# A change to a kernel

A Trainium2 kernel in Tile. Each change is traced through the code before it is run; then its result is given, and at the end why.

## The inputs

From the reference program:

~~~python
D_MODEL = 1024
BATCH = 1
SEQ = 512
DEPTH = 2
N_MIXERS = 2
RMS_EPS = 1e-6
GM_CHUNK = 128
GM_WIDTH = 2 * D_MODEL
GM_GROUPS = 8
GM_GROUP_DIM = GM_WIDTH // GM_GROUPS
RET_QK_DIM = 256
RET_HEADS = D_MODEL // RET_QK_DIM
RET_V_DIM = 2 * D_MODEL // RET_HEADS
RET_CHUNK = 128
ROPE_BASE = 10000.0
D_FF = 4 * D_MODEL
N_A = (DEPTH + 1) // 2
N_B = DEPTH // 2
kernel_name = "hybrid_gmlp_retention_trunk"
_drawn_inputs = setup_inputs
def setup_inputs(seed: int = 0) -> dict:
    key = jax.random.key(seed)
    ks = jax.random.split(key, 16)
    f32 = jnp.float32
    nrm = lambda k, shape, scale: jax.random.normal(k, shape, f32) * scale
    return {
        "x": nrm(ks[0], (BATCH, SEQ, D_MODEL), 1.0),
        "norm_mix_g": 1.0 + nrm(ks[1], (DEPTH, D_MODEL), 0.02),
        "norm_ffn_g": 1.0 + nrm(ks[2], (DEPTH, D_MODEL), 0.02),
        "a_w_in": nrm(ks[3], (N_A, D_MODEL, 2 * GM_WIDTH), D_MODEL ** -0.5),
        "a_b_in": nrm(ks[4], (N_A, 2 * GM_WIDTH), 0.02),
        "a_v_norm_g": 1.0 + nrm(ks[5], (N_A, GM_WIDTH), 0.02),
        "a_w_s": nrm(ks[6], (N_A, GM_GROUPS, GM_CHUNK, GM_CHUNK), GM_CHUNK ** -0.5),
        "a_b_s": 1.0 + nrm(ks[7], (N_A, GM_GROUPS, GM_CHUNK), 0.02),
        "a_w_out": nrm(ks[8], (N_A, GM_WIDTH, D_MODEL), GM_WIDTH ** -0.5),
        "b_w_in": nrm(ks[9], (N_B, D_MODEL, 2 * RET_HEADS * (RET_QK_DIM + RET_V_DIM)), D_MODEL ** -0.5),
        "b_head_norm_g": 1.0 + nrm(ks[10], (N_B, RET_HEADS * RET_V_DIM), 0.02),
        "b_w_out": nrm(ks[11], (N_B, RET_HEADS * RET_V_DIM, D_MODEL), (RET_HEADS * RET_V_DIM) ** -0.5),
        "mlp_w1": nrm(ks[12], (DEPTH, D_MODEL, D_FF), D_MODEL ** -0.5),
        "mlp_w2": nrm(ks[13], (DEPTH, D_FF, D_MODEL), D_FF ** -0.5),
        "final_norm_g": 1.0 + nrm(ks[14], (D_MODEL,), 0.02),
    }
def setup_inputs(seed=0):
    import zlib
    import numpy as np
    out = dict(_drawn_inputs(seed))
    spreads = {}
    factors = {'a_b_in': 2.947,
     'a_v_norm_g': 16.573,
     'a_b_s': 18.127,
     'b_head_norm_g': 147.601,
     'final_norm_g': 23.462,
     'norm_ffn_g': 4.578}
    for name, (base, spread) in spreads.items():
        noise = np.random.default_rng([zlib.crc32(name.encode()), seed]).standard_normal(out[name].shape)
        drawn = base * np.exp(spread * noise) if base else spread * noise
        out[name] = __import__('jax').numpy.asarray(drawn.astype(out[name].dtype))
    for name, factor in factors.items():
        out[name] = (out[name] * factor).astype(out[name].dtype)
    return out
~~~

## The kernel

This version passes the check below. Parts that the changes do not touch are left out, as marked.

~~~python
from contextlib import ExitStack
import numpy as np
import concourse.bass as bass
import concourse.tile as tile
from concourse import mybir
from concourse.masks import make_identity
from concourse._compat import with_exitstack
F32 = mybir.dt.float32
F32R = mybir.dt.float32r
I32 = mybir.dt.int32
AF = mybir.ActivationFunctionType
ALU = mybir.AluOpType
PSUM = bass.MemoryType.PSUM
P = 128
T = 512
D = 1024
KD = D // P
NT = T // P
FF = 4096
GW = 2048
H = 4
DK = 256
DV = 512
EPS = 1e-6
GELU_C = 0.7978845608028654
GELU_K = 0.044715
class Raw:
    def __init__(self, src, parts=1, adds=(), over=None):
# ... lines 29 to 37 stand in the diff
        raw = Raw(w[rows[0] : rows[1], c : c + 256].rearrange("(k p) n -> p k n", p=P))
        for i in range(2):
            out.append(Piece(raw, (slice(None), slice(None), slice(i * P, (i + 1) * P)), [P, 8, P]))
    return out
def pieces_t(w, rows, cols, parts=1):
    out = []
    for r in range(rows[0], rows[1], 512):
        raw = Raw(w[r : r + 512, cols[0] : cols[1]].rearrange("(k p) n -> p k n", p=P), parts)
        for i in range(2):
            out.append(Piece(raw, (slice(None), slice(2 * i, 2 * i + 2), slice(None)), [P, 2, 512]))
    return out
def pieces_o(w, rows, cols):
    out = []
    for c in range(cols[0], cols[1], 512):
        raw = Raw(w[rows[0] : rows[1], c : c + 512].rearrange("(k p) n -> p k n", p=P))
        for i in range(2):
            out.append(Piece(raw, (slice(None), slice(None), slice(i * 256, (i + 1) * 256)), [P, 4, 256]))
    return out
@with_exitstack
def trunk(ctx, tc, x, norm_mix_g, norm_ffn_g, a_w_in, a_b_in, a_v_norm_g, a_w_s, a_b_s, a_w_out,
          b_w_in, b_head_norm_g, b_w_out, mlp_w1, mlp_w2, final_norm_g, trig, decay, out):
    nc = tc.nc
# ... lines 60 to 66 stand in the diff
    ahead = {"raws": 2}
    def big(shape, dt, name):
        return bigp.tile(shape, dt, tag="big", name=name)
    def tmp(name, tag, bufs=2):
        return work.tile([P, T], F32, tag=tag, name=name, bufs=bufs)
    def zt(name):
        return tmp(name, "z", 4)
    def z2t(name):
        return tmp(name, "z2", 4)
    def acc(name):
        return psum.tile([P, 512], F32, tag="acc", name=name, bufs=6)
    def mis(name):
        return psum.tile([P, 512], F32, tag="mis", name=name, bufs=2)
    def f32(ap):
        return ap.bitcast(F32)
    ident = keep.tile([P, P], F32, name="ident")
    onesr = keep.tile([P, P], F32R, name="onesr")
    rows = keep.tile([P, P], F32, name="rows")
    rows2 = keep.tile([16, P], F32, name="rows2")
    gT = keep.tile([P, 80], F32, name="gT")
    wide = keep.tile([P, D], F32, name="wide")
    rbc, r2bc = wide[:, 0:T], wide[:, T:D]
    r4 = keep.tile([P, NT], F32, name="r4")
    rh4 = keep.tile([P, NT], F32, name="rh4")
    vgh = keep.tile([P, 16], F32, name="vgh")
    ssqv = keep.tile([P, NT, 4], F32, name="ssqv")
    rs4 = keep.tile([P, NT], F32, name="rs4")
    r2 = keep.tile([P, NT], F32, name="r2")
    ssf = keep.tile([P, NT, 2], F32, name="ssf")
    ms0 = keep.tile([P, NT], F32, name="ms0")
# ... lines 97 to 104 stand in the diff
        norm_mix_g.rearrange("l (k p) -> (l k) p", p=P),
        norm_ffn_g.rearrange("l (k p) -> (l k) p", p=P),
        a_v_norm_g.rearrange("l (k p) -> (l k) p", p=P),
        b_head_norm_g.rearrange("l (k p) -> (l k) p", p=P),
        a_b_in[0:1, 0:GW].rearrange("l (k p) -> (l k) p", p=P),
    ]
    nc.scalar.dma_start(out=rows2, in_=vecs[0])
    nc.scalar.copy(out=onesr, in_=rows)
    MIX, FFN, VG, HG, BU = 0, 16, 32, 48, 64
    order, steps, raws, pending = [], [], [], []
    pos = {"raw": 0, "piece": 0, "low": 0, "done": 0}
    def load_part(r):
        if r.tile is None:
            r.tile = big([P] + list(r.src.shape[1:]), F32, f"raw{raws.index(r)}")
        s = r.src.shape[1] // r.parts
        i = r.done
        nc.sync.dma_start(out=r.tile[:, i * s : (i + 1) * s, :], in_=r.src[:, i * s : (i + 1) * s, :])
        r.done += 1
    def load_raws(upto):
        while pos["raw"] < min(upto, len(raws)):
            r = raws[pos["raw"]]
            if r.over is not None:
                if r.over.split < 2:
                    return
                r.tile, r.done = r.over.tile, r.parts
            while r.done < r.parts:
                load_part(r)
            for src in r.adds:
                nc.gpsimd.dma_start(out=r.tile, in_=src, accum_op=ALU.add)
            pos["raw"] += 1
    def prep_tiles(i):
        p = order[i]
        p.hi = wts.tile(p.shape, F32R, tag="wH", name=f"wH{i}", bufs=4)
        p.lo = wts.tile(p.shape, F32R, tag="wL", name=f"wL{i}", bufs=3)
    def prep(upto, low=None):
# ... lines 140 to 155 stand in the diff
    def advance():
        for g in list(pending):
            if next(g, "end") == "end":
                pending.remove(g)
    def flush():
        while pending:
            advance()
    def refill():
        n = pos["done"]
        prep(n + (LOOK if n >= 4 else 1), n + (LOOK - 1 if n >= 4 else 1))
# ... lines 166 to 173 stand in the diff
    def mm3(ps, ah, al, bh, bl, start, stop, resumed=False):
        for i, (a, b) in enumerate(((ah, bh), (ah, bl), (al, bh))):
            nc.tensor.matmul(ps, lhsT=a, rhs=b, start=start and i == 0, stop=stop and i == 2, skip_group_check=resumed)
    state = {}
# ... lines 178 to 184 stand in the diff
    def squares(k, gcol):
        if k == 0:
            state["ssq"] = tmp(f"ssq{gcol}", "ssq", 1)
            nc.scalar.activation(state["ssq"], xT[k], AF.Square)
        else:
            sq = tmp(f"sq{gcol}_{k}", "sq")
            nc.scalar.activation(sq, xT[k], AF.Square)
            nc.gpsimd.tensor_tensor(out=state["ssq"], in0=state["ssq"], in1=sq, op=ALU.add)
    def rsqrt(dst, a, n, name):
        y, t = [work.tile([P, n], F32, tag=f"rs{i}_{n}", name=f"{name}_{i}", bufs=2) for i in range(2)]
        nc.vector.tensor_scalar(out=t.bitcast(I32), in0=a.bitcast(I32), scalar1=1, scalar2=None, op0=ALU.logical_shift_right)
        nc.vector.tensor_scalar(out=y.bitcast(I32), in0=t.bitcast(I32), scalar1=-1.0, scalar2=float(0x5F3759DF - (1 << 31)), op0=ALU.mult, op1=ALU.add)
        for i in range(3):
            nc.vector.tensor_mul(t, y, y)
            nc.vector.scalar_tensor_tensor(out=t, in0=t, scalar=0.5, in1=a, op0=ALU.mult, op1=ALU.mult)
            nc.vector.scalar_tensor_tensor(out=dst if i == 2 else y, in0=t, scalar=1.5, in1=y, op0=ALU.subtract, op1=ALU.mult)
# ... lines 201 to 205 left out
    def split(src, name, low=nc.vector):
        tag = "uz" if src.shape[1] == T else "small"
        hi, lo = [work.tile(list(src.shape), F32R, tag=tag, name=f"{name}_{i}", bufs=2) for i in range(2)]
        nc.scalar.copy(out=hi, in_=src)
        low.tensor_tensor(out=lo, in0=src, in1=f32(hi), op=ALU.subtract)
        return hi, lo
    def stats(ssq, dst, scale, name):
        hi, lo = split(ssq, f"st_{name}", nc.gpsimd)
        yield
        ps = mis(f"st_{name}")
        nc.tensor.matmul(ps, lhsT=onesr, rhs=hi, start=True, stop=False)
        nc.tensor.matmul(ps, lhsT=onesr, rhs=lo, start=False, stop=True)
        own = tmp(f"own_{name}", "uz")
# ... lines 219 to 226 left out
        for part in split(src, f"sp_{name}"):
# ... lines 228 to 231 left out
        ps = mis(f"bc_{name}")
        nc.tensor.matmul(ps, lhsT=onesr, rhs=d[0], start=True, stop=False)
        nc.tensor.matmul(ps, lhsT=onesr, rhs=d[1], start=False, stop=True)
        nc.scalar.copy(out=dst, in_=ps)
# ... lines 236 to 244 left out
    def mm_o(p, t, ps, bH, bL):
        ts = slice(t * P, (t + 1) * P)
        for k in range(4):
            mm3(ps, p.hi[:, k, ts], p.lo[:, k, ts], bH[:, k, :], bL[:, k, :], k == 0, k == 3)
    def feat(p, bufs, evac, name, behind=None, bank=acc):
        def run(p):
            ps = bank(name)
            mm_f(p, ps, *bufs(), range(8), 7)
            advance()
            refill()
            if behind:
                behind()
            launch(evac(ps))
        step(run, p)
    def feat_late(p, q, evacs, name):
        def run(p, q):
            pa, pb = acc(f"{name}a"), acc(f"{name}b")
            flush()
            for r, ps in ((p, pa), (q, pb)):
                mm_f(r, ps, hH, hL, range(7), 7)
            for r, ps in ((p, pa), (q, pb)):
                mm_f(r, ps, hH, hL, [7], 7)
            advance()
            refill()
            launch(evacs[0](pa))
            launch(evacs[1](pb))
        step(run, p, q)
    def tokens(plist, bufs, evac, name, behind=None, last=None):
        accs = {}
        behind = behind or {}
        def one(i):
            def run(p):
                if i == 0:
                    for n in range(NT):
                        accs[n] = acc(f"{name}_{n}")
                aH, aL = bufs()
                for n in range(NT):
                    s = slice(n * P, (n + 1) * P)
                    for k in range(2):
                        kk = 2 * i + k
                        mm3(accs[n], aH[kk][:, s], aL[kk][:, s], p.hi[:, k, :], p.lo[:, k, :], kk == 0, kk == 7)
                advance()
                refill()
                if i in behind:
                    behind[i]()
                if i == 3:
                    for n in range(NT):
                        launch(evac(n, accs[n]))
            return run
        for i, p in enumerate(plist[:2] if last else plist):
            step(one(i), p)
        if last:
            step(lambda *ps: last(bufs, accs, evac, *ps), *plist[2:])
    def hs():
        return hH, hL
    win = a_w_in[0]
    v_raw, gu, yH, yL, bx = {}, {}, {}, {}, {}
    xr2 = [big([P, 2, NT, 256], F32, f"xr{b}") for b in range(2)]
    xb = x.rearrange("o (n p) d -> p (o n) d", p=P)
    def load_x(b, h=None):
        s = slice(0, 256) if h is None else slice(h * P, (h + 1) * P)
        nc.sync.dma_start(out=xr2[b // 2][:, b % 2, :, s], in_=xb[:, :, b * 256 + s.start : b * 256 + s.stop])
    def load_a():
        bx["v"] = big([P, GW], F32, "bvb")
        nc.sync.dma_start(out=bx["v"], in_=a_b_in[0, GW : 2 * GW].partition_broadcast(P))
        bx["ws"] = big([P, 2, 8, P], F32, "ws")
        nc.sync.dma_start(out=bx["ws"][:, 0], in_=a_w_s[0].rearrange("g t s -> t g s"))
    def columns(src, lo, hi):
        n = hi - lo
        ps = mis(f"g_t{lo}")
        nc.tensor.transpose(ps[:, 0:n], src[0:n, :], ident[0:n, 0:n])
        nc.vector.tensor_copy(gT[:, lo:hi], ps[:, 0:n])
    def x_chunk(k, first=None):
        ps = (mis, acc)[k // 2 % 2](f"xt{k}")
# ... lines 319 to 324 stand in the diff
            first[1]()
            nc.vector.scalar_tensor_tensor(out=hL[k], in0=ps, scalar=g, in1=f32(hH[k]), op0=ALU.mult, op1=ALU.subtract)
            nc.scalar.copy(out=xT[k], in_=ps)
        else:
            nc.scalar.copy(out=xT[k], in_=ps)
            norm_split(k, MIX)
    def ws_prep():
        w = bx["ws"]
        for i in range(2):
            ps = mis(f"wst{i}")
            for g in range(4):
                nc.tensor.transpose(ps[:, g * P : (g + 1) * P], w[:, 0, 4 * i + g, :], ident)
            nc.scalar.copy(out=w[:, 1, 4 * i : 4 * i + 4, :], in_=ps.rearrange("p (g t) -> p g t", t=P))
# ... lines 338 to 340 left out
        nc.gpsimd.tensor_scalar(out=bsh, in0=bsh, scalar1=0.5, scalar2=None, op0=ALU.mult)
        nc.gpsimd.tensor_scalar(out=vgh, in0=gT[:, VG : VG + 16], scalar1=0.5, scalar2=None, op0=ALU.mult)
    def gelu2(dst, z, z2):
        nc.vector.scalar_tensor_tensor(out=z2, in0=z2, scalar=1.0 / GELU_K, in1=z, op0=ALU.add, op1=ALU.mult)
        nc.scalar.activation(z2, z2, AF.Tanh, scale=GELU_C * GELU_K)
        yield
        nc.vector.scalar_tensor_tensor(out=dst, in0=z2, scalar=1.0, in1=z, op0=ALU.add, op1=ALU.mult)
    def evac_v(j):
        def ev(n, ps):
            if n == 0:
                v_raw[j] = big([P, NT, 512], F32, f"v{j}")
            z, z2 = zt(f"vz{j}_{n}"), z2t(f"vs{j}_{n}")
            nc.vector.scalar_tensor_tensor(out=z, in0=ps, scalar=r4[:, n : n + 1], in1=bx["v"][:, j * 512 : (j + 1) * 512], op0=ALU.mult, op1=ALU.add)
            nc.scalar.activation(z2, z, AF.Square)
            yield
            yield from gelu2(v_raw[j][:, n, :], z, z2)
            nc.scalar.activation(z2, v_raw[j][:, n, :], AF.Square, accum_out=ssqv[:, n, j : j + 1])
        return ev
# ... lines 359 to 370 left out
    def evac_u(f):
        def ev(ps):
            j, c = f // 4, f % 4
            if c == 0:
                gu[j] = big([P, 4, T], F32, f"gu{j}")
            z, z2 = zt(f"uz{f}"), z2t(f"us{f}")
            nc.vector.tensor_mul(z, ps, rbc)
            nc.scalar.activation(z, z, AF.Identity, bias=gT[:, BU + f : BU + f + 1])
            nc.scalar.activation(z2, z, AF.Square)
            yield
            yield from gelu2(gu[j][:, c, :], z, z2)
        return ev
    def gate(f):
        j, c, g = f // 4, f % 4, f // 2
        ps = mis(f"sg{f}")
        for n in range(NT):
            nc.tensor.matmul(ps[:, n * P : (n + 1) * P], lhsT=v_raw[j][:, n, c * P : (c + 1) * P], rhs=bx["ws"][:, 1, g, :], start=True, stop=True)
        def gen():
            if c == 0:
                yH[j] = big([P, 4, T], F32R, f"yH{j}")
                yL[j] = big([P, 4, T], F32R, f"yL{j}")
            s = zt(f"sg{f}")
            nc.vector.scalar_tensor_tensor(
# ... lines 394 to 397 left out
                op0=ALU.mult,
                op1=ALU.add,
            )
            nc.gpsimd.tensor_tensor(out=s, in0=s, in1=gu[j][:, c, :], op=ALU.mult)
            yield
            nc.scalar.copy(out=yH[j][:, c, :], in_=s)
            yield
            nc.vector.tensor_sub(out=yL[j][:, c, :], in0=s, in1=f32(yH[j][:, c, :]))
        launch(gen())
    def evac_x(gcol=None, scaled=False):
        def ev(i, ps):
            if scaled:
                t = tmp(f"xs{i}", "uz")
                nc.vector.tensor_mul(t, ps, r2bc)
                nc.vector.tensor_add(xT[i], xT[i], t)
            else:
                nc.vector.tensor_add(xT[i], xT[i], ps)
# ... lines 415 to 428 stand in the diff
                    if behind:
                        behind()
                ev(2 * i + t, ps)
        step(run, p)
    def nxt(g, times=1):
        return lambda: [next(g, None) for _ in range(times)]
    nrm = norm("mix0")
    vl = [pieces_t(win, (0, D), (GW + 512 * j, GW + 512 * (j + 1)), parts=4 if j == 0 else 1) for j in range(4)]
    accs0 = {}
    def two_chunks(i):
        prep(i + 2)
        for k in (2 * i + 2, 2 * i + 3):
            x_chunk(k)
        for k in (2 * i, 2 * i + 1):
            squares(k, MIX)
    def v0(i):
        def run(p):
            if i == 0:
                for n in range(NT):
                    accs0[n] = acc(f"v0_{n}")
            if i in (1, 2):
                two_chunks(i)
            for k in range(2):
# ... lines 452 to 454 left out
                if i == 3:
                    prep(5 + k)
                    if k == 0:
                        squares(6, MIX)
                        squares(7, MIX)
                    next(nrm)
                wh, wl = p.hi[:, k, :], p.lo[:, k, :]
# ... lines 462 to 501 left out
    do(advance)
    for i in range(4):
        O(1, i, 8 + i)
        if i == 2:
            do(lambda: v_scale(3))
# ... lines 507 to 510 left out
    do(flush)
    for i in range(4):
        O(3, i)
    aH, aL = {}, {}
    def evac_a(q, i):
        def ev(ps):
            b = 2 * q + i // 4
            if i % 4 == 0:
                aH[b] = big([P, 4, T], F32R, f"aH{q}_{i}")
                aL[b] = big([P, 4, T], F32R, f"aL{q}_{i}")
            h, l = aH[b][:, i % 4, :], aL[b][:, i % 4, :]
            r, s = zt(f"r{i}"), z2t(f"rr{i}")
            nc.scalar.activation(r, ps, AF.Relu)
            nc.scalar.activation(s, r, AF.Square)
            nc.vector.tensor_mul(h, r, r)
            yield
            nc.vector.tensor_sub(out=l, in0=s, in1=f32(h))
        return ev
    def acts(q):
# ... lines 530 to 563 stand in the diff
    tab, qk, vv, pp, oo, gt = {}, {}, {}, {}, {}, {}
    POFF = [0, 512, 896, 1152]
    def load_b():
        tab["t"] = big([P, 4, T], F32, "trg")
        nc.sync.dma_start(out=tab["t"][:, 0:2, :], in_=trig)
        tab["d"] = big([P, H, T], F32, "dec")
        nc.sync.dma_start(out=tab["d"], in_=decay)
    def trig_scaled():
        for i in range(2):
            nc.vector.tensor_mul(tab["t"][:, 2 + i, :], tab["t"][:, i, :], rbc)
    def rope(h, which, pa, pb):
        cos, sin = tab["t"][:, 2, :], tab["t"][:, 3, :]
        if which == 0:
            qk[h] = (big([P, 4, T], F32R, f"qkH{h}"), big([P, 4, T], F32R, f"qkL{h}"))
        m = [zt(f"m{h}{which}{i}") for i in range(4)]
# ... lines 579 to 582 left out
        nc.gpsimd.tensor_tensor(out=m[0], in0=m[0], in1=m[1], op=ALU.subtract)
        nc.gpsimd.tensor_tensor(out=m[2], in0=m[2], in1=m[3], op=ALU.add)
        yield
        for i, mm in ((0, m[0]), (1, m[2])):
            hi, lo = qk[h][0][:, 2 * which + i, :], qk[h][1][:, 2 * which + i, :]
            nc.scalar.copy(out=hi, in_=mm)
            nc.vector.tensor_sub(out=lo, in0=mm, in1=f32(hi))
    def qk_unit(h, behind=None):
        behind = behind or {}
        for which in range(2):
            c0 = (QW, KW)[which] + h * DK
            pl = pieces_f(bw, (0, D), (c0, c0 + DK))
            got = []
            def evac(ps, which=which, got=got):
                got.append(ps)
                return rope(h, which, *got) if len(got) == 2 else iter(())
            for i in range(2):
                feat(pl[i], hs, evac, f"qk{h}{which}{i}", behind.get(2 * which + i))
    def evac_vv(h):
        def ev(n, ps):
            if n == 0:
                vv[h] = (big([P, NT, DV], F32R, f"vvH{h}"), big([P, NT, DV], F32R, f"vvL{h}"))
            hi, lo = vv[h][0][:, n, :], vv[h][1][:, n, :]
            nc.scalar.activation(hi, ps, AF.Copy, scale=r4[:, n : n + 1])
            nc.vector.scalar_tensor_tensor(out=lo, in0=ps, scalar=r4[:, n : n + 1], in1=f32(hi), op0=ALU.mult, op1=ALU.subtract)
            return iter(())
        return ev
    def scores(h, j):
# ... lines 611 to 614 left out
        ps = mis(f"sc{h}{j}")
# ... lines 616 to 618 left out
        def gen():
            pm = tmp(f"pm{h}{j}", "sq")
            hi, lo = pp[h][0][:, POFF[j] : POFF[j] + n], pp[h][1][:, POFF[j] : POFF[j] + n]
# ... lines 622 to 626 left out
    def av(h, c):
# ... lines 628 to 630 left out
        ph, pl = pp[h]
        ps = mis(f"av{h}{c}")
# ... lines 633 to 666 left out
    def evac_g(h, c):
        def ev(ps):
            if c == 0:
                gt[h] = big([P, 4, T], F32, f"gt{h}")
            z, s = zt(f"gz{h}{c}"), z2t(f"gs{h}{c}")
            nc.vector.tensor_mul(z, ps, rbc)
            nc.scalar.activation(s, z, AF.Sigmoid)
            yield
            nc.vector.tensor_mul(gt[h][:, c, :], z, s)
        return ev
    def v_unit(h, behind=None):
        tokens(pieces_t(bw, (0, D), (VW + h * DV, VW + (h + 1) * DV)), hs, evac_vv(h), f"vv{h}", behind)
    def g_unit(h, behind):
        pl = pieces_f(bw, (0, D), (GWT + h * DV, GWT + (h + 1) * DV))
        for i in range(4):
            feat(pl[i], hs, evac_g(h, i), f"g{h}_{i}", behind.get(i))
    def o_unit(h, gcol=None, behind=None):
        behind = behind or {}
        pl = pieces_o(b_w_out[0], (h * DV, (h + 1) * DV), (0, D))
# ... lines 686 to 701 left out
    o_unit(0, behind=finish_head(1))
# ... lines 703 to 712 left out
        ps = mis(f"tt{c}{n}")
        for k in range(4):
            nc.tensor.transpose(ps[:, k * P : (k + 1) * P], xT[4 * c + k][:, n * P : (n + 1) * P], ident)
        nc.scalar.copy(out=xtok[c][:, n, :], in_=ps)
    nrm_f1 = norm("ffn1")
    def s2():
        next(nrm_f1, None)
        nc.vector.tensor_mul(r2, r4, r4)
    def evac_last(q, c):
        def ev(n, ps):
            xv = xtok[c][:, n, :]
            nc.vector.scalar_tensor_tensor(out=xv, in0=ps, scalar=r2[:, n : n + 1], in1=xv, op0=ALU.mult, op1=ALU.add)
            if q == 3:
                nc.scalar.activation(tmp(f"fsq{c}{n}", "sq"), xv, AF.Square, accum_out=ssf[:, n, c : c + 1])
                if c == 0:
                    nc.vector.tensor_scalar(out=ms0[:, n : n + 1], in0=ssf[:, n, 0:1], scalar1=1.0 / D, scalar2=EPS, op0=ALU.mult, op1=ALU.add)
                nc.gpsimd.tensor_tensor(out=xv, in0=xv, in1=wide[:, 512 * c : 512 * (c + 1)], op=ALU.mult)
            return iter(())
# ... lines 731 to 752 left out
    def ends(bufs, accs, evac, *ps):
        aH, aL = bufs()
# ... lines 755 to 777 left out
    def evac_n(q, i):
        def ev(ps):
            b = 2 * q + i // 4
            if i % 4 == 0:
                aF[b] = big([P, 4, T], F32, f"aF{q}_{i}")
            a = aF[b][:, i % 4, :]
            if "rbc" in state:
                r = zt(f"r{i}")
                nc.vector.scalar_tensor_tensor(out=r, in0=ps, scalar=0.0, in1=rbc, op0=ALU.max, op1=ALU.mult)
                nc.scalar.activation(a, r, AF.Square)
                return
            nc.scalar.activation(a, ps, AF.Relu)
            while "rbc" not in state:
                yield
            nc.vector.tensor_mul(a, a, rbc)
            nc.scalar.activation(a, a, AF.Square)
            yield
        return ev
    def seven(q):
        w = mlp_w2[1]
        def part(i, j):
            r, c = 1024 * q + 512 * i, 512 * j
            return w[r : r + 512, c : c + 512].rearrange("(k p) n -> p k n", p=P)
        t1 = Raw(part(0, 0), adds=[part(0, 1)])
        t2 = Raw(part(1, 1), adds=[part(1, 1)], over=t1)
        t4 = Raw(part(1, 0), adds=[part(1, 0)], over=t2)
        wraws = [Raw(part(0, 0)), t1, Raw(part(1, 0)), t2, Raw(part(1, 1)), Raw(part(0, 1), adds=[part(1, 1)]), t4]
        pl = [[Piece(r, (slice(None), slice(2 * i, 2 * i + 2), slice(None)), [P, 2, 512]) for i in range(2)] for r in wraws]
        lo_t, hi_t = slice(0, T // 2), slice(T // 2, T)
        sums, parts, banks = {}, {}, {}
        def block(h, ts, c):
            return aF[2 * q + h][:, 2 * c : 2 * c + 2, ts]
        def half(v):
            return v.rearrange("p (k t) -> p k t", t=T // 2)
        def make(s):
            def src(c):
# ... lines 814 to 828 left out
            for c in range(2):
                v = src(c)
                hi, lo = sp[:, 0, 2 * c : 2 * c + 2, :], sp[:, 1, 2 * c : 2 * c + 2, :]
# ... lines 832 to 836 left out
        def one(s, i):
            def run(p):
                bk = BANK[s]
                if i == 0 and s in FIRST:
                    banks[bk] = [acc(f"sm{q}{bk}{t}") for t in range(2)]
                sp = parts[s]
                for t in range(2):
                    ts = slice(t * P, (t + 1) * P)
                    for k in range(2):
                        kk = 2 * i + k
                        mm3(banks[bk][t], sp[:, 0, kk, ts], sp[:, 1, kk, ts], p.hi[:, k, :], p.lo[:, k, :], s in FIRST and kk == 0, kk == 3, True)
                advance()
                refill()
                if i == 0 and s < 6:
                    make(s + 1)
                if i == 1:
                    (m, n), op = OUT[s]
                    for t in range(2):
                        xv = xtok[n][:, 2 * m + t, :]
                        nc.vector.tensor_tensor(out=xv, in0=xv, in1=banks[bk][t], op=op)
            return run
        return (lambda: make(0)), [lambda s=s: [step(one(s, i), pl[s][i]) for i in range(2)] for s in range(7)]
    def got_rbc():
        next(nrm_f1, None)
        state["rbc"] = True
    tt = {2: [(0, 0), (0, 1)], 3: [(0, 2)], 4: [(0, 3)], 5: [(1, 0)], 6: [(1, 1)], 7: [(1, 2), (1, 3)]}
    norms = {2: nxt(nrm_f1), 3: s2, 4: nxt(nrm_f1), 5: got_rbc}
    def behind_up0(i):
        for a in tt.get(i, []):
            to_tokens(*a)
        if i in norms:
            norms[i]()
    def load_gain():
        nc.sync.dma_start(out=wide, in_=final_norm_g.partition_broadcast(P))
        nc.vector.tensor_scalar_mul(wide, wide, 0.125)
    pl = pieces_f(mlp_w1[1], (0, D), (0, 1024))
    do(lambda: ahead.update(raws=4))
    feat_late(pl[0], pl[1], (evac_n(0, 0), evac_n(0, 1)), "up10")
    for i in range(2, 8):
        feat(pl[i], hs, evac_n(0, i), f"up10_{i}", lambda i=i: behind_up0(i))
    for q in range(3):
        pl = pieces_f(mlp_w1[1], (0, D), (1024 * (q + 1), 1024 * (q + 2)))
        first, products = seven(q)
        do(first)
        for i in range(8):
            feat(pl[i], hs, evac_n(q + 1, i) if q < 2 else evac_a(3, i), f"up1{q + 1}_{i}", bank=mis)
            if i < 7:
                products[i]()
    do(load_gain)
    down_t(3)
    for h in range(2):
        load_x(0, h)
        load_part(raws[0])
    load_x(1)
    load_part(raws[0])
    load_part(raws[0])
    load_x(2)
    load_raws(2)
    load_x(3)
    for i in range(1, 5):
        nc.sync.dma_start(out=rows[(i - 1) * 16 : i * 16, :], in_=vecs[i])
    load_a()
    warm = mis("warm")
    for _ in range(5):
        nc.tensor.matmul(warm[:, 0:P], lhsT=ident, rhs=ident, start=True, stop=True)
    columns(rows2, 0, 16)
# ... lines 903 to 910 stand in the diff
        pos["done"] += len(ps)
        fn(*ps)
        refill()
        if pos["done"] >= 100 and not loaded_b:
            load_b()
            loaded_b = True
    flush()
_INS = ["x", "norm_mix_g", "norm_ffn_g", "a_w_in", "a_b_in", "a_v_norm_g", "a_w_s", "a_b_s", "a_w_out",
        "b_w_in", "b_head_norm_g", "b_w_out", "mlp_w1", "mlp_w2", "final_norm_g"]
_OUTS = [((1, T, D), "float32")]
def _tables():
    f = np.float32
    lin = np.arange(DK // 2, dtype=f) * f(1.0 / (DK // 2 - 1))
    lin[-1] = 1.0
    inv = f(1.0) / np.power(10000.0, lin.astype(np.float64)).astype(f)
    ang = (np.arange(T, dtype=f)[:, None] * inv[None, :]).astype(np.float64)
    trig = np.stack([np.cos(ang).T, np.sin(ang).T], axis=1).astype(f)
    lg = np.log((f(1.0) - f(2.0) ** (f(-5.0) - np.arange(H, dtype=f))).astype(f)).astype(np.float64)
    diff = np.arange(T)[None, :] - np.arange(P)[:, None]
# ... lines 930 to 932 left out
def kernel(**inputs):
# ... lines 934 to 940 left out
    for name, a in given:
        a = np.ascontiguousarray(a)
        arrays[f"in_{name}_dram"] = a
        args.append(nc.dram_tensor(f"in_{name}_dram", a.shape, mybir.dt.from_np(a.dtype), kind="ExternalInput").ap())
    for i, (shape, dtype) in enumerate(_OUTS):
        dt = mybir.dt.from_np(np.dtype(dtype))
        args.append(nc.dram_tensor(f"out_{i}_dram", shape, dt, kind="ExternalOutput").ap())
# ... lines 948 to 952 left out
~~~

## The check

Each version is built for the chip and then run in the instruction-level simulator with its race detector on. The run must end, and the outputs must be finite and agree with the reference within bounds. A version can fail by a data race, a semaphore race, a deadlock, NaN or inf, wrong values, a read of memory that it has not written, or a refusal by the build. The simulator fills memory that was never written with NaN and refuses most reads of bytes that still belong to an earlier tile. Tile gives a tile its slot at its first write; tiles of one tag take their slots in the order in which the code first writes them, while other ready work may be reordered; a deadlock over slots is found when the kernel is built.

## Change 1, to the kernel above

~~~diff
--- before.py
+++ after.py
@@ -29,9 +29,10 @@
         self.src, self.parts, self.tile, self.done = src, parts, None, 0
         self.adds, self.over, self.split = adds, over, 0
 class Piece:
-    def __init__(self, raw, view, shape):
-        self.raw, self.view, self.shape = raw, view, shape
-        self.hi = self.lo = None
+    def __init__(self, raw, view, shape, raws=(), make=None, over=None):
+        self.raws, self.view, self.shape = [raw, *raws], view, shape
+        self.make, self.over = make, over
+        self.src = self.hi = self.lo = None
 def pieces_f(w, rows, cols):
     out = []
     for c in range(cols[0], cols[1], 256):
@@ -60,7 +61,7 @@
     ctx.enter_context(tc.manual_schedule())
     keep = ctx.enter_context(tc.tile_pool(name="keep", bufs=1))
     wts = ctx.enter_context(tc.tile_pool(name="wts", bufs=3))
-    bigp = ctx.enter_context(tc.tile_pool(name="bigp", bufs=14))
+    bigp = ctx.enter_context(tc.tile_pool(name="bigp", bufs=18))
     work = ctx.enter_context(tc.tile_pool(name="work", bufs=2))
     psum = ctx.enter_context(tc.tile_pool(name="psum", bufs=6, space=PSUM))
     LOOK = 3
@@ -97,8 +98,7 @@
     keep.tile([P, 320], F32, name="fill")
     xT2 = [big([P, 4, T], F32, f"xT{b}") for b in range(2)]
     xT = [xT2[k // 4][:, k % 4, :] for k in range(KD)]
-    hH = [keep.tile([P, T], F32R, name=f"hH{k}") for k in range(KD)]
-    hL = [keep.tile([P, T], F32R, name=f"hL{k}") for k in range(KD)]
+    hH, hL = [None] * KD, [None] * KD
     make_identity(nc, ident)
     nc.gpsimd.memset(rows, 1.0)
     vecs = [
@@ -140,16 +140,23 @@
         low = upto if low is None else low
         while pos["piece"] < min(upto, len(order)):
             p = order[pos["piece"]]
-            load_raws(raws.index(p.raw) + ahead["raws"])
+            for r in p.raws:
+                load_raws(raws.index(r) + ahead["raws"])
+            if p.over is not None:
+                lower(order.index(p.over) + 1)
             prep_tiles(pos["piece"])
-            nc.scalar.copy(out=p.hi, in_=p.raw.tile[p.view])
+            p.src = p.make() if p.make else p.raws[0].tile[p.view]
+            nc.scalar.copy(out=p.hi, in_=p.src)
             pos["piece"] += 1
+        lower(low)
+    def lower(low):
         while pos["low"] < min(low, len(order)):
             p = order[pos["low"]]
-            nc.vector.tensor_sub(out=p.lo, in0=p.raw.tile[p.view], in1=f32(p.hi))
-            p.raw.split += 1
+            nc.vector.tensor_sub(out=p.lo, in0=p.src, in1=f32(p.hi))
+            for r in p.raws:
+                r.split += 1
             pos["low"] += 1
-            load_raws(raws.index(p.raw) + ahead["raws"])
+            load_raws(raws.index(p.raws[-1]) + ahead["raws"])
     def launch(g):
         if next(g, "end") != "end":
             pending.append(g)
@@ -166,8 +173,7 @@
     def step(fn, *ps):
         for p in ps:
             order.append(p)
-            if p.raw not in raws:
-                raws.append(p.raw)
+            raws.extend(r for r in p.raws if r not in raws)
         steps.append((fn, ps))
     def do(fn):
         step(lambda: fn())
@@ -178,7 +184,13 @@
     def norm_chunk(k, gcol):
         norm_split(k, gcol)
         squares(k, gcol)
+    def fresh_h(k):
+        if k % 4 == 0:
+            for h, n in ((hH, "hH"), (hL, "hL")):
+                t = big([P, 4, T], F32R, f"{n}{k}")
+                h[k : k + 4] = [t[:, i, :] for i in range(4)]
     def norm_split(k, gcol):
+        fresh_h(k)
         g = gT[:, gcol + k : gcol + k + 1]
         nc.vector.tensor_scalar_mul(hH[k], xT[k], g)
         nc.vector.scalar_tensor_tensor(out=hL[k], in0=xT[k], scalar=g, in1=f32(hH[k]), op0=ALU.mult, op1=ALU.subtract)
@@ -319,6 +331,7 @@
         for n in range(NT):
             nc.tensor.transpose(ps[:, n * P : (n + 1) * P], xr2[k // 4][:, k // 2 % 2, n, (k % 2) * P : (k % 2 + 1) * P], ident)
         if first:
+            fresh_h(k)
             g = gT[:, MIX + k : MIX + k + 1]
             first[0]()
             nc.vector.tensor_scalar_mul(hH[k], ps, g)
@@ -415,14 +428,15 @@
             if gcol is not None:
                 norm_chunk(i, gcol)
         return ev
-    def out_piece(p, i, h, name, gcol=None, before=None, behind=None):
-        ev = evac_x(gcol)
+    def out_piece(p, i, h, name, gcol=None, before=None, behind=None, act=None, bank=acc, scaled=False):
+        ev = evac_x(gcol, scaled)
+        hi, lo = act or (yH, yL)
         def run(p):
             if before:
                 before()
             for t in range(2):
-                ps = acc(f"{name}{h}_{i}{t}")
-                mm_o(p, t, ps, yH[h], yL[h])
+                ps = bank(f"{name}{h}_{i}{t}")
+                mm_o(p, t, ps, hi[h], lo[h])
                 if t == 1:
                     advance()
                     refill()
@@ -530,34 +544,147 @@
         def get():
             return tuple([d[j][:, c, :] for j in (2 * q, 2 * q + 1) for c in range(4)] for d in (aH, aL))
         return get
-    def up(l, q, behind=None, late=False):
-        pl = pieces_f(mlp_w1[l], (0, D), (1024 * q, 1024 * (q + 1)))
+    HT = T // 2
+    hb, sums = {}, {}
+    def half(v):
+        return v.rearrange("p (k t) -> p k t", t=HT)
+    def halves(gcol):
+        hn = [big([P, 4, T], F32, f"hn{gcol}_{c}") for c in range(2)]
+        def part(c, j, l):
+            return hn[c][:, 2 * j : 2 * j + 2, l * HT : (l + 1) * HT]
+        for c in range(2):
+            for j in range(2):
+                for u in range(2):
+                    k = 4 * j + 2 * c + u
+                    nc.vector.scalar_tensor_tensor(out=hn[c][:, 2 * j + u, :], in0=xT[k], scalar=gT[:, gcol + k : gcol + k + 1], in1=rbc, op0=ALU.mult, op1=ALU.mult)
+                yield
+        def block(name, c, v, sign=1.0):
+            if c == 0:
+                hb[name] = big([P, 2, 4, HT], F32R, f"hb{gcol}_{name}")
+            hi, lo = [hb[name][:, i, 2 * c : 2 * c + 2, :] for i in range(2)]
+            if sign == 1.0:
+                nc.scalar.copy(out=hi, in_=v)
+                nc.vector.tensor_sub(out=lo, in0=v, in1=f32(hi))
+            else:
+                nc.scalar.activation(hi, v, AF.Copy, scale=sign)
+                nc.vector.scalar_tensor_tensor(out=lo, in0=v, scalar=sign, in1=f32(hi), op0=ALU.mult, op1=ALU.subtract)
+        for c in range(2):
+            block("n11", c, part(c, 0, 0), -1.0)
+            yield
+        for c in range(2):
+            nc.vector.tensor_sub(out=part(c, 0, 0), in0=part(c, 0, 0), in1=part(c, 0, 1))
+            block("t1", c, part(c, 0, 0))
+            yield
+        for c in range(2):
+            nc.vector.tensor_add(out=part(c, 0, 0), in0=part(c, 0, 0), in1=part(c, 1, 1))
+            block("t2", c, part(c, 0, 0))
+            yield
+        for c in range(2):
+            block("21", c, part(c, 1, 0))
+            yield
+        for c in range(2):
+            nc.vector.tensor_sub(out=part(c, 0, 1), in0=part(c, 0, 1), in1=part(c, 1, 1))
+            block("t3", c, part(c, 0, 1))
+            yield
+        for c in range(2):
+            block("22", c, part(c, 1, 1))
+            yield
+        for c in range(2):
+            nc.vector.tensor_sub(out=part(c, 1, 0), in0=part(c, 1, 0), in1=part(c, 0, 0))
+            block("t4", c, part(c, 1, 0))
+            yield
+    def seven_f(w, c0, evac, name):
+        f = [Raw(w[:, c0 + 256 * i : c0 + 256 * (i + 1)].rearrange("(k p) n -> p k n", p=P)) for i in range(2)]
+        def part(i, j):
+            return f[i].tile[:, 4 * j : 4 * j + 4, :]
+        def add(slot, a, b):
+            def make():
+                if "t" not in sums:
+                    sums["t"] = big([P, 2, 4, HT], F32, "sums")
+                t = sums["t"][:, slot]
+                nc.vector.tensor_add(out=t, in0=part(*a), in1=t if b is None else part(*b))
+                return t
+            return make
+        def piece(i, j):
+            return Piece(f[i], (slice(None), slice(4 * j, 4 * j + 4), slice(None)), [P, 4, HT])
+        def total(a, b, slot=0, over=None):
+            return Piece(f[0], None, [P, 4, HT], raws=[f[1]], make=add(slot, a, b), over=over)
+        s1 = total((1, 0), (1, 1))
+        s2 = total((0, 0), None, over=s1)
+        s4 = total((0, 1), None, over=s2)
+        plan = [("a", piece(0, 0), "n11"), ("c", s1, "t1"), ("a", s2, "t2"), ("b", piece(0, 1), "21"),
+                ("a", total((0, 0), (1, 0), 1), "t3"), ("c", s4, "22"), ("a", piece(1, 1), "t4")]
+        banks, kept = {}, {}
+        def snap(key, bank, scale=1.0):
+            kept[key] = z2t(f"{name}{key}")
+            nc.scalar.activation(kept[key], banks[bank], AF.Copy, scale=scale)
+        def quarter(i, l, bank, key, op):
+            z = zt(f"{name}z{i}{l}")
+            nc.vector.tensor_tensor(out=z, in0=banks[bank], in1=kept[key], op=op)
+            launch(evac(i, l, z, False))
+        then = [lambda: snap("s", "a", -1.0), lambda: snap("e", "c"), lambda: snap("v", "a"),
+                lambda: quarter(0, 0, "b", "s", ALU.add), lambda: quarter(1, 1, "a", "e", ALU.subtract),
+                lambda: quarter(0, 1, "c", "v", ALU.subtract), lambda: launch(evac(1, 0, banks["a"], True))]
+        def one(n):
+            bank, _, hname = plan[n]
+            def run(p):
+                first = bank not in banks
+                if first:
+                    banks[bank] = acc(f"{name}{bank}")
+                h = hb[hname]
+                for u in range(2):
+                    us = slice(u * P, (u + 1) * P)
+                    for k in range(4):
+                        mm3(banks[bank][:, u * HT : (u + 1) * HT], p.hi[:, k, us], p.lo[:, k, us], h[:, 0, k, :], h[:, 1, k, :],
+                            first and u == 0 and k == 0, k == 3, True)
+                advance()
+                refill()
+                then[n]()
+            return run
+        return [lambda n=n: step(one(n), plan[n][1]) for n in range(7)]
+    def evac_a7(b):
+        def ev(i, l, v, in_psum):
+            if b not in aH:
+                aH[b] = big([P, 4, T], F32R, f"aH{b}")
+                aL[b] = big([P, 4, T], F32R, f"aL{b}")
+            h, lo = [d[b][:, 2 * i : 2 * i + 2, l * HT : (l + 1) * HT] for d in (aH, aL)]
+            r, s = zt(f"ar{b}{i}{l}") if in_psum else v, z2t(f"as{b}{i}{l}")
+            nc.scalar.activation(r, v, AF.Relu)
+            nc.scalar.activation(s, r, AF.Square)
+            nc.vector.tensor_mul(h, half(r), half(r))
+            yield
+            nc.vector.tensor_sub(out=lo, in0=half(s), in1=f32(h))
+        return ev
+    def down_b(b, gcol=None, scaled=False, behind=None):
+        pl = pieces_o(mlp_w2[0], (512 * b, 512 * (b + 1)), (0, D))
         behind = behind or {}
-        i = 0
-        if late:
-            feat_late(pl[0], pl[1], (evac_a(q, 0), evac_a(q, 1)), f"up{l}{q}")
-            i = 2
-        while i < 8:
-            feat(pl[i], hs, evac_a(q, i), f"up{l}{q}_{i}", behind.get(i))
-            i += 1
-    def down(l, q, gcol=None):
-        pl = pieces_f(mlp_w2[l], (1024 * q, 1024 * (q + 1)), (0, D))
-        ev = evac_x(gcol, True)
-        do(flush)
-        for i in range(8):
-            def evac(ps, i=i):
-                ev(i, ps)
-                return iter(())
-            feat(pl[i], acts(q), evac, f"dn{l}{q}_{i}")
+        return [lambda i=i: out_piece(pl[i], i, b, "dn", gcol, act=(aH, aL), bank=mis, scaled=scaled, behind=behind.get(i)) for i in range(4)]
     nrm_f0 = norm("ffn0", square=True)
-    up(0, 0, {2: nxt(nrm_f0), 3: nxt(nrm_f0, 2), 5: nxt(nrm_f0)}, late=True)
-    up(0, 1)
-    down(0, 0)
-    up(0, 2)
-    down(0, 1)
-    up(0, 3)
-    down(0, 2)
-    down(0, 3, gcol=MIX + 8)
+    h7 = halves(FFN)
+    build = nxt(h7)
+    do(lambda: ahead.update(raws=3))
+    pl = pieces_f(mlp_w1[0], (0, D), (0, 1024))
+    feat_late(pl[0], pl[1], (evac_a(0, 0), evac_a(0, 1)), "up00")
+    do(nxt(nrm_f0))
+    hooks = {2: nxt(nrm_f0), 3: nxt(nrm_f0), 4: nxt(nrm_f0), 5: nxt(h7, 3), 6: nxt(h7, 3), 7: nxt(h7, 4)}
+    for i in range(2, 8):
+        feat(pl[i], hs, evac_a(0, i), f"up00_{i}", hooks[i])
+    do(flush)
+    for d in down_b(0, scaled=True, behind={0: nxt(h7, 2), 1: build, 2: nxt(h7, 2), 3: build}):
+        d()
+    for b in range(2, 8):
+        x7 = seven_f(mlp_w1[0], 512 * b, evac_a7(b), f"up0{b}")
+        dn = down_b(b - 1, scaled=b == 2)
+        for n, m in ((0, None), (1, 0), (2, None), (3, 1), (4, None), (5, 2), (6, 3)):
+            x7[n]()
+            if b == 2:
+                do(build)
+            if m is not None:
+                dn[m]()
+    do(lambda: (flush(), sums.clear(), hb.clear()))
+    do(lambda: ahead.update(raws=2))
+    for d in down_b(7, gcol=MIX + 8):
+        d()
     bw = b_w_in[0]
     QW, KW, VW, GWT = 0, H * DK, 2 * H * DK, 2 * H * DK + H * DV
     nrm1 = norm("mix1")
@@ -903,8 +1030,8 @@
     prep_tiles(0)
     for k in range(2):
         p = order[0]
-        x_chunk(k, [lambda: nc.scalar.copy(out=p.hi[:, k, :], in_=p.raw.tile[:, k, :]),
-                    lambda: nc.vector.tensor_sub(out=p.lo[:, k, :], in0=p.raw.tile[:, k, :], in1=f32(p.hi[:, k, :]))])
+        x_chunk(k, [lambda: nc.scalar.copy(out=p.hi[:, k, :], in_=p.raws[0].tile[:, k, :]),
+                    lambda: nc.vector.tensor_sub(out=p.lo[:, k, :], in0=p.raws[0].tile[:, k, :], in1=f32(p.hi[:, k, :]))])
     pos["piece"] = pos["low"] = 1
     loaded_b = False
     for fn, ps in steps:
~~~

### Trace

1. Hunks in diff order.
 - `Piece`: takes `raws`, `make`, `over`; `src` holds what is split.
 - `bigp`: 14 to 18 slots of 8 KiB. `hH`/`hL` leave `keep` and become four `big` tiles.
 - `prep`/`lower`: load every raw of a piece, lower the `over` piece first, then call `make`.
 - `step`: registers all raws.
 - `fresh_h`: new `hH`/`hL` tiles at k = 0 and 4, called from `norm_split` and `x_chunk`.
 - `out_piece`: gains `act`, `bank`, `scaled`.
 - Layer 0 FFN: `up`/`down` are replaced by `halves`, `seven_f`, `evac_a7`, `down_b`. These use, among others, tags `big`, `z`, `z2`, `uz` and PSUM tags `acc`, `mis`.
 - Start-up: `p.raw` becomes `p.raws[0]`.

2. Space. `keep` loses 16 tiles of 512 fp32, 16 x 2048 = 32768 bytes. `bigp` gains 4 x 8192 = 32768 bytes. Every new `big` tile ([P,4,512], [P,2,4,256], raw [P,8,256]) is 8192 bytes. The new pieces are [P,4,256], 4096 bytes like the old. The sum is unchanged.

3. Is the seven-product algebra right? Let A be the weight blocks (feature half i, contraction half j) and B the activations (j, token half l).
 - Bank a after n=0: A00·(-B00). `snap("s","a",-1.0)` keeps A00·B00.
 - Bank c after n=1: (A10+A11)(B00-B01), kept as e.
 - Bank a adds (A00+A10+A11)(B00-B01+B11), kept as v.
 - Bank b = A01·B10; b+s = A00B00+A01B10 = C00.
 - Bank a adds (A00+A10)(B01-B11). Then a-e: B00 has coefficients -A00+(A00+A10+A11)-(A10+A11) = 0. B01 has -(A00+A10+A11)+(A00+A10)+(A10+A11) = A10. B11 has (A00+A10+A11)-(A00+A10) = A11. This is C11.
 - Bank c adds (A01+A00+A10+A11)·B11. In c-v, B00 gives (A10+A11)+A00-(A00+A10+A11) = 0, B01 gives A00, B11 gives A01. This is C01.
 - Bank a adds A11(B10-(B00-B01+B11)). B00 leaves A10, B01 leaves 0, B11 leaves 0, B10 leaves A11. This is C10.
 The three quarter calls and the last `evac(1, 0, ...)` use exactly these indices.

4. Are the B blocks made in the right order? `halves` yields 4 times for `hn`, then twice per block. Hooks 5, 6 and 7 give 3+3+4 = 10 steps, ending with t2. `down_b(0)` gives 2+1+2+1: 21, t3, 22. The `build` calls after X0 and X1 give t4, first read at n=6. `hn` is complete at hook 6, before `down_b(0)` adds into `xT`. `rbc` comes from `nrm_f0`, advanced four times by hook 4, as many as the old hooks made in total. The generator body is left out. k = 4j+2c+u agrees with both `part` and the `2*c : 2*c+2` placement.

5. In-place `sums` slot 0: can s2 overwrite s1 before s1's low part is taken? `lower(order.index(p.over) + 1)` precedes `p.make()`, and likewise for s4 over s2. The next block's s1 is prepared at X6, and s4 (X5) was lowered at X4. Slot 1 is used once per block. Closed.

6. PSUM bits. `first and u == 0 and k == 0` sets `first_mm` once per bank. The Trainium skill's PSUM page says this clears the whole 2 KiB bank on the quadrants written, so u=1 finds clear bits and overwrites. Later products into a and c add. It also says a synchronised read in mid-group is allowed; the snaps and quarters are ordinary tracked reads. Banks: `acc` needs a, b, c per block, two blocks fit in six; the downs use `mis`.

7. Scaling. Blocks 0 and 1 come from unnormalised `hH`, so `scaled=True` for `down_b(0)` and for `b == 2` (block 1). Blocks 2 to 7 use `hn`, already times `rbc`, and are unscaled. `out_piece` writes `xT[2i+t]`, and `pieces_o` gives four 256-column pieces. Correct.

8. `z2` slots: s, e, v and as00 fill four. as11 takes s's slot, freed by quarter (0,0); as01 and as10 find those of as00, freed in d1's `advance`, and of e, freed by quarter (1,1). No cycle. For `in_psum`, `r` is a `zt` tile, so `half(r)` is valid SBUF. Operands are legal: no GpSimd operand in PSUM, and one PSUM input per vector operation.

9. `big` slots, the tight place. Piece order: D0..D3, then X0 X1 d0 X2 X3 d1 X4 X5 d2 X6 d3. Raw order: f0 f1 w0 w1 F0 F1. At step m, pieces to m+3 are prepared and raws to index+2 loaded. At D3, preparing d0 loads F0. Live: xT 2, hn 2, hb 6, aH1/aL1 2, sums 1, raws f0 f1 w0 w1 F0 5, total 18. After X0, `block("t4", 0, ...)` asks for the nineteenth. Does that deadlock? w0 is freed once d1 is copied and lowered, in the refills of d0 and X2. X0, X1, d0 and X2 read n11, t1, t2 and aH1, all written, and need no new `big` tile before that. So w0 can be released while t4's first write waits, provided other ready work may pass it; work outside the tag may be reordered. If `manual_schedule` froze the ScalarE order, d1's copy would sit behind t4's copy and the build would find a cycle. No printed line shows that it does.

10. Steady blocks: xT 2, hb 7, sums 1, old aH/aL 2 make 12. At X3, f0 is already dead (its last read is s4's `make`), leaving f1, w1, F0 and new aH/aL: 17; F1 makes 18. At d2, w0' with w1, F0, F1 and four activation tiles is also 18. This fits exactly.

11. `load_b` at `pos["done"] >= 100`: before the blocks 48+8+4 = 60 pieces, so it fires after X4 of b=5, with 18 live. trg and dec take the slots of f1 (lowered at X5) and w1 (lowered at d2). In b=6, F0' waits for w0'. aH6 takes f0's slot, and aL6 waits for f1, freed when X6 is lowered at X5. None of those releases needs a later `big` tile. With reordering there is progress, and without it a second cycle.

12. `hH` by reference: `hs()` returns the lists at run time, and each layer's new tiles replace entries where the old code overwrote the same bytes. `p.raws[0]` at start-up names the same raw. `hb` and `sums` are cleared after `flush()`. Closed.

13. Forecast: algebra, coverage, PSUM flags and space hold. The riskiest access is t4's first write with 18 slots held; it closes through w0's release, which the lines of X0 to X2 reach without any further `big` tile. The remaining doubt is a slot deadlock if the manual schedule admits no overtaking. A pass is somewhat likelier.

Verdict before the run: it passes the check (chance of passing: 57 in 100).

### Result

The version deadlocked.

~~~text
DeadlockException: Deadlock detected!
Tile hb16_22_2773 (needed by I-2774, InstTensorCopy from kernel.py::566) is waiting for a slot of tag 'big' of pool 'bigp' (bufs=18); all of that tag's slots are held by aH0_0_2351, aH0_4_2504, aL0_0_2352, aL0_4_2505, hb16_21_2683, hb16_n11_2588, hb16_t1_2631, hb16_t2_2638, hb16_t3_2727, hn16_0_2543, hn16_1_2544, raw30_2537, raw31_2624, raw32_2720, raw33_2762, sums_2766, xT0_87, xT1_88.
Tile dn0_31_2795 (needed by I-2796, InstMatmult from kernel.py::182) is waiting for a slot of tag 'mis' of pool 'psum' (bufs=2); all of that tag's slots are held by dn0_21_2749, dn0_30_2779.
If the tiles on a line above must be live at the same time, raise bufs= for their tag or give some of them another tag.
  line 1075, in kernel: with _tile.TileContext(nc) as tc:
~~~

## Trying a fix

The first line of the message is block 22's first write, at D2's second `h7` step. D2's refill prepares X1, whose raws are `raw30` and `raw31`; `ahead` 3 therefore loads through `raw33`, and its `make` opens `sums`. Live: `xT` 2, `hn` 2, `hb` 5, activations 4, raws 4, `sums` 1, total 18; 22 is the nineteenth. `aH0_0` and `aL0_0` end only with D3's matmuls. The second line shows why those stop: `dn0_31` needs a `mis` slot, and `dn0_21`'s evacuation is coded after 22. Step 9 began its count at D3, too late. A repair can give back one slot at D2 and again at t4. Keeping the default look-ahead of 2 does both; `raw33` feeds nothing before d2. The now idle reset goes too.

~~~diff
--- before.py
+++ after.py
@@ -663,5 +663,4 @@
     h7 = halves(FFN)
     build = nxt(h7)
-    do(lambda: ahead.update(raws=3))
     pl = pieces_f(mlp_w1[0], (0, D), (0, 1024))
     feat_late(pl[0], pl[1], (evac_a(0, 0), evac_a(0, 1)), "up00")
@@ -683,5 +682,4 @@
                 dn[m]()
     do(lambda: (flush(), sums.clear(), hb.clear()))
-    do(lambda: ahead.update(raws=2))
     for d in down_b(7, gcol=MIX + 8):
         d()
~~~

Block 22 becomes the eighteenth tile. At D3 block 0's activations end before `raw33` loads, making 17, and t4 makes 18. Steady blocks stay within 18 until `load_b`. Its `dec`, and then the next blocks' loads, wait on the sync queue for `f1`, `w1` or old activations, whose last reads need no waiting tile. The remaining risk is a left-out layer 1 line or a value fault that the deadlock hid; a pass is likely. Chance of passing: 82 in 100.

The patched version passed the check.

The run confirms that two raws of look-ahead let the build finish and the values agree; it was not run on a chip. The patch cures the fault for the check and gives up only the third raw of look-ahead, from layer 0's first up products to the last step before `down_b(7)`. The hooks still stand before the evacuations, and block 22 and t4 each fill the last slot, so one more live tile at either would have to wait again. The forecast's slot counts and the `load_b` waits were not printed by the run; they rest on the code. Dropping the idle reset was not tested alone.

## Why change 1 failed

The rule: a tile waits until its tag has a free slot, as the message says; this closes into a deadlock when no held slot can come free until the blocked write is done, here because a last reader waits on work coded behind that write. That VectorE keeps this order here is likely, not printed. Before the change, `down` passed no `behind` to `feat`, so no new `big` tile was opened by a hook between a down product and its evacuation.

On a chip. The build stops while the instructions are being ordered, so no program exists and nothing reaches a chip.

The trace in hindsight. Step 4 had the steps "2+1+2+1: 21, t3, 22" but never set them against the pieces; doing so puts the first step of 22 in D2, with block 0's pair still due in D3.

Step 6 closed with "the downs use `mis`" and did not follow the two banks, though `behind()` stands before `ev` in the run.

Steps 9 and 11 leaned on overtaking; `tc.manual_schedule()` was printed, and the check's general line that other ready work may be reordered does not show that overtaking is allowed under it. The stall that step 9 expected at t4 was never reached; in the patched version t4 is the eighteenth tile. Step 13 carried the error on: the first write to be blocked was that of 22, two pieces before t4's. Step 10's exact fit belongs to the longer look-ahead and was not run: the patched version loads F0 and F1 later. Step 11's waits belong to it too: in the patched version `dec` and later loads still wait behind `load_b`, but by the printed lines `aL6` is the eighteenth tile at d1 and no longer waits for f1.

Step 5's "s4 (X5) was lowered at X4" is one step late: `refill` lowers two pieces past the running one, so d1 lowers it; nothing turns on this.

To carry over. When a change builds tiles in hooks between products, count the tag's slots at each first write, keeping every operand whose last product is still to come. Where the count passes the slots, check whether any slot can come free without work that waits behind the blocked write, such as the emptying of that product's PSUM bank.
